# A change to a kernel

A Trainium2 kernel in raw Bass. Each change is traced through the code before it is run; then its result is given, and at the end why.

## The inputs

From the reference program:

~~~python
D_MODEL = 1024
BATCH = 1
SEQ = 256
DEPTH = 1
GRID_W = 64
CTX_LEN = 256
HEAD_DIM = 64
ROPE_THETA = 10000.0
NORM_EPS = 1e-6
Q_BLOCK = 128
DIFF_HEADS = 4
DIFF_V_DIM = 2 * HEAD_DIM
DIFF_WIDTH = DIFF_HEADS * DIFF_V_DIM
GQA_Q_HEADS = 8
GQA_KV_HEADS = 2
GQA_GROUP = GQA_Q_HEADS // GQA_KV_HEADS
GQA_WIDTH = GQA_Q_HEADS * HEAD_DIM
MIX_WIDTH = DIFF_WIDTH + GQA_WIDTH
GQA_KV_WIDTH = GQA_KV_HEADS * HEAD_DIM
IN_COLS = 3 * DIFF_WIDTH + GQA_WIDTH + 2 * GQA_KV_WIDTH
_IN_SPLITS = (DIFF_WIDTH, 2 * DIFF_WIDTH, 3 * DIFF_WIDTH,
              3 * DIFF_WIDTH + GQA_WIDTH, 3 * DIFF_WIDTH + GQA_WIDTH + GQA_KV_WIDTH)
PEER_HEADS = 8
PEER_N_KEYS = 128
PEER_N_EXPERTS = PEER_N_KEYS * PEER_N_KEYS
PEER_QUERY_DIM = 256
PEER_HALF = PEER_QUERY_DIM // 2
PEER_TOPK = 16
PEER_CHUNK = 128
CONV_WIDTH = 512
CONV_K = 31
HGRN_HEADS = 4
HGRN_DK = 128
HGRN_DV = 128
HGRN_KW = HGRN_HEADS * HGRN_DK
HGRN_VW = HGRN_HEADS * HGRN_DV
CHUNK = 64
MEM_LEN = 256
XA_HEADS = 4
TOP_K = 2
def setup_inputs(seed=0):
    out = dict(first_inputs(seed))
    for name, value in second_inputs(seed + 1).items():
        if name != "x":
            out[name + "_2"] = value
    return out
def setup_inputs(seed=0):
    import zlib
    import numpy as np
    out = dict(_drawn_inputs(seed))
    spreads = {}
    factors = {'norm1_g': 5.014,
     'norm2_g': 5.535,
     'diff_lq1': 8.0,
     'diff_subln_g': 2.946,
     'gqa_q_norm_g': 8.0,
     'gqa_k_norm_g': 8.0,
     'norm_mix_g_2': 3.256,
     'conv_ln_g_2': 25.837,
     'conv_ln_b_2': 28.834,
     'hgrn_onorm_g_2': 7.222,
     'norm_xa_g_2': 8.0,
     'norm_mem_g_2': 4.026,
     'router_group_b_2': 64.0,
     'router_expert_b_2': 29.304,
     'final_norm_g_2': 7.861,
     'diff_lq2': 2.9,
     'conv_b_2': 8.0,
     'norm_ffn_g_2': 8.0,
     'router_group_w_2': 2.99,
     'router_expert_w_2': 2.887,
     'moe_w_gate_2': 2.777}
    for name, (base, spread) in spreads.items():
        noise = np.random.default_rng([zlib.crc32(name.encode()), seed]).standard_normal(out[name].shape)
        drawn = base * np.exp(spread * noise) if base else spread * noise
        out[name] = jnp.asarray(drawn.astype(out[name].dtype))
    for name, factor in factors.items():
        out[name] = (out[name] * factor).astype(out[name].dtype)
    return out
~~~

## The kernel

This version passes the check below. Parts that the changes do not touch are left out, as marked.

~~~python
import math
from contextlib import ExitStack
import numpy as np
import concourse.bass as bass
from concourse import mybir
F32 = mybir.dt.float32
F32R = mybir.dt.float32r
U32 = mybir.dt.uint32
I32 = mybir.dt.int32
ALU = mybir.AluOpType
ACT = mybir.ActivationFunctionType
AX = mybir.AxisListType.X
P = 128
D = 1024
KT = D // P
T = 256
TT = T // P
HD = 64
NH_DIFF = 4
EPS = 1e-6
LAMBDA_INIT = 0.8 - 0.6 * math.exp(-0.3 * 0)
UNIT = 1024
RING = 4
PH, PKEYS, PTOP = 8, 128, 16
# ... lines 25 to 30 left out
BLOCKS = 2 * PH * PTOP
STAGES = TT * PH
# ... lines 33 to 36 left out
EARLY = 8
FIRST_TILE, LAST_TILE, BOTH = (0,), (1,), (0, 1)
QUERIES = [(n, FIRST_TILE) for n in range(EARLY)] + [(8, BOTH), (9, BOTH), (6, LAST_TILE), (10, BOTH), (7, LAST_TILE), (11, BOTH),
# ... lines 40 to 117 left out
def base(name):
    return BASE[name]
def build(nc, t):
    ctx = ExitStack()
    with ctx:
# ... lines 123 to 128 left out
        def S(name):
            name = FAMILY.get(name, name)
            if name not in sems:
                sems[name] = ctx.enter_context(nc.semaphore(name))
            return sems[name]
        def three(ap, n):
            return ap.rearrange("p (a b) -> p a b", a=n)
        def wide(ap, n):
            return ap.unsqueeze(1).broadcast_to([P, n, ap.shape[1]])
        def each(ap, n):
            return ap.unsqueeze(2).broadcast_to([P, ap.shape[1], n])
# ... lines 140 to 142 left out
        X = sb("X", KT * T)
        H = sb("H", KT * T)
        ring = sb("ring", RING * 2 * UNIT)
        big = sb("big", P * T)
        misc = sb("misc", 2300 + 4096)
        small, work = misc[:, 0:2300], misc[:, 2300:6396]
        bank = [ctx.enter_context(nc.psum_tensor(f"bank{i}", [P, 512], F32)) for i in range(8)]
# ... lines 150 to 152 left out
        def v(name, i=0, n=1):
            a, _ = VEC[name]
            return vec[:, a + i:a + i + n]
        def area(start, cols):
            return big[:, start:start + cols]
        ident, ones, halves, swap = cst("ident"), cst("ones"), cst("halves"), cst("swap")
        Xv, Hv = three(X[:], KT), three(H[:], KT)
        mod3 = three(modT[:], 48)
# ... lines 161 to 187 left out
        early = [area(17408, UNIT), area(6528, UNIT), area(7552, UNIT), small[:, 700:1724], area(10240, UNIT), area(11264, UNIT),
                 area(14848, UNIT), area(15872, UNIT)]
# ... lines 190 to 194 left out
        mod_in = (misc[:, 252:2300], misc[:, 4348:6396])
# ... lines 196 to 217 left out
        digit_u, digit = three(small[:, 508:540].bitcast(U32), 2), three(small[:, 540:572], 2)
        sif, ids = three(small[:, 572:604], 2), three(small[:, 604:636], 2)
        rows_f = small[:, 636:652]
# ... lines 221 to 234 stand in the diff
        up = area(0, 4 * (CONV_K - 1 + T)).rearrange("p (c t) -> p c t", c=4)
        cv = area(1152, 1024).rearrange("p (c t) -> p c t", c=4)
        caT = three(area(2176, 1024), 4)
# ... lines 238 to 254 left out
        w_hi = [split_parts[:, a:a + UNIT] for a in (4096, 5120)]
        first_parts = [nc.alloc_sbuf_tensor_at(f"first{i}_parts", [P, cols], F32R, offset=place_of[where] + 4 * a).ap()
                       for i, (where, a, cols) in enumerate((("big", 17408, 2048), ("H", 0, 2048), ("big", 19456, 4096),
# ... lines 258 to 265 left out
        fg_mix = small[:, 660:668]
# ... lines 267 to 281 left out
        slot_at += [[H[:], work[:, 2048:4096]], [X[:], work[:, 0:2048]]]
# ... lines 283 to 365 left out
        def _(sp):
            def load_pair(n, src):
                s = n % RING
                sp.dma_start(ring[:, s * 2 * UNIT:(s + 1) * 2 * UNIT], src).then_inc(S(f"ring_full{s}"), 16)
# ... lines 370 to 410 left out
            sp.wait_ge(S(f"gathered{(BLOCKS - 1) % GATHERS}"), 16 * ((BLOCKS - 1) // GATHERS + 1))
# ... lines 412 to 414 left out
            for m in range(RING, PAIRS2):
# ... lines 416 to 424 left out
                if m == 32:
                    sp.dma_start(ffn_g, t["ffn_g"].broadcast_to([P, D])).then_inc(S("router_in"), 16)
# ... lines 427 to 462 left out
            sp.dma_start(fin_g, t["final_g"].broadcast_to([P, D])).then_inc(S("final_in"), 16)
# ... lines 464 to 482 left out
        def _(pool):
# ... lines 484 to 489 left out
            for b in range(BLOCKS):
                if b % PTOP == 0:
                    pool.wait_ge(S("rows_ready"), b // PTOP + 1)
                if b >= GATHERS:
                    pool.wait_ge(S("block_done"), b - GATHERS + 1)
# ... lines 495 to 497 left out
        def _(act):
            chain = [0]
            def link(ins):
                chain[0] += 1
                ins.then_inc(S("act_own"), 1)
                act.wait_ge(S("act_own"), chain[0])
# ... lines 504 to 511 left out
            act.activation(sq[:, :, T:2 * T], Xv, ACT.Square).then_inc(S("sq1_ready"), 1)
            act.wait_ge(S("ctx_in"), 16)
            act.activation(sq[:, :, 0:T], ctxT, ACT.Square).then_inc(S("sq1_ready"), 1)
            act.wait_ge(S("ss1_ready"), base("ss1_ready") + 1)
            act.wait_ge(S("eps_ready"), base("eps_ready") + 1)
            act.activation(rs1, bank[6][:], ACT.Sqrt, scale=1.0 / D, bias=eps).then_inc(S("std1_ready"), 1)
            for n in range(4):
                first_done(act, "mod", 4 * n + 3)
                act.activation(mod_rows[:, n * 512:(n + 1) * 512], bank[n][:], ACT.Copy).then_inc(S("mod_rows_taken"), 1)
            act.wait_ge(S("gs1_ready"), base("gs1_ready") + 1)
            for k in range(KT):
                act.wait_ge(S("normed1"), k + 1)
                act.activation(hAll[:, k, 0:T], hAll[:, k, 0:T], ACT.Identity, scale=gs_c[:, k:k + 1],
                               bias=mod3[:, k, 1:2]).then_inc(S("h_ctx_ready"), 1)
# ... lines 526 to 529 left out
            for half in range(2):
                c = slice(4 * half, 4 * half + 4)
                act.activation(hAll_hi[:, c, :], hAll[:, c, :], ACT.Copy).then_inc(S("hAll_hi_ready"), 1)
            def lead_in(m):
# ... lines 534 to 538 left out
                act.activation(high_of(m), split_unit(m), ACT.Copy).then_inc(S("in_hi_ready"), 1)
            dst = {"dk": lambda i: dkT[:, i, :], "gk": lambda i: gkT, "dq": lambda i: dqT[:, i, :],
                   "gq": lambda i: gqT[:, i, :], "gv": lambda i: gvs, "dv": lambda i: dvs[:, 2 * (i % 2):2 * (i % 2) + 2, 2 * P * (i // 2):2 * P * (i // 2 + 1)]}
            for n, (what, i) in enumerate(W_IN_UNITS):
# ... lines 543 to 546 left out
                act.activation(dst[what](i), src, ACT.Copy).then_inc(S("win_taken"), 1)
                if n in (6, 7, 8, 9, 10, 12):
                    lead_in((6, 7, 8, 9, 10, 12).index(n))
                if (what, i) == ("gk", 0):
                    act.wait_ge(S("win_taken"), n + 1)
                    act.activation(sq[:, 0, :], gkT, ACT.Square).then_inc(S("sqg_ready"), 1)
                if what == "gq":
                    act.wait_ge(S("win_taken"), n + 1)
                    act.activation(sq[:, 2 + i // 2, (i % 2) * T:(i % 2 + 1) * T], gqT[:, i, :], ACT.Square).then_inc(S("sqg_ready"), 1)
                if n in (8, 14, 15):
                    j = (8, 14, 15).index(n)
                    act.wait_ge(S("ssg_ready"), base("ssg_ready") + j + 1)
                    act.activation((rsk, rsg[:, 0:512], rsg[:, 512:1024])[j], bank[6][:], ACT.Sqrt, scale=1.0 / HD,
                                   bias=eps).then_inc(S("stdg_ready"), 1)
                if n == 13:
                    act.wait_ge(S("rest_summed"), 1)
                    act.activation(rest_rows, bank[7][:], ACT.Copy).then_inc(S("rest_rows_taken"), 1)
            set_table(ACT.Exp)
            act.wait_ge(S("rest_summed"), 2)
            act.activation(rest_rows, bank[7][:], ACT.Copy).then_inc(S("rest_rows_taken"), 1)
            def exps(i):
                slot = P_slot(i)
                for r in range(2):
# ... lines 570 to 573 left out
                    act.activation(Pb[:, slot, r, :], bank[score_bank(i, r)][:], ACT.Exp, scale=HD ** -0.5,
                                   bias=nmx[:, c:c + 1], accum_out=rsum[:, c:c + 1]).then_inc(S("exp_ready"), 1)
# ... lines 576 to 582 left out
            def square_od(tt):
                act.wait_ge(S("o_taken"), 8 * tt + 4)
                act.activation(sqo, oT[:, tt, 0:4, :].rearrange("p a b -> p (a b)"), ACT.Square).then_inc(S(("sqo_ready", "sqo1_ready")[tt]), 1)
            def root_od0():
                act.wait_ge(S("sso_ready"), base("sso_ready") + 1)
                act.activation(rs_od, bank[0][:], ACT.Sqrt, scale=1.0 / P, bias=eps).then_inc(S("stdo_ready"), 1)
            def root_od1():
                act.wait_ge(S("sso1_ready"), base("sso1_ready") + 1)
                act.activation(rs_od, bank[2][:], ACT.Sqrt, scale=1.0 / P, bias=eps).then_inc(S("stdo1_ready"), 1)
            def square_x1(ks):
                for k in ks:
                    act.wait_ge(S("x1_ready"), base("x1_ready") + k + 1)
                    act.activation(sq2[0][:, k, :], Xv[:, k, 0:P], ACT.Square).then_inc(S("sq2_ready"), 1)
            def square_x1_last():
                act.wait_ge(S("x1_ready"), base("x1_ready") + 16)
                act.activation(sq2[1], Xv[:, :, P:T], ACT.Square).then_inc(S("sq2b_ready"), 1)
            def root_x1(tt):
                name = ("ss2_ready", "ss2b_ready")[tt]
                act.wait_ge(S(name), base(name) + 1)
                act.activation(rs2, bank[7 - tt][:, 0:P], ACT.Sqrt, scale=1.0 / D, bias=eps).then_inc(
                    S(("std2_ready", "std2b_ready")[tt]), 1)
            def shift_h2(tt):
                for k in range(KT):
                    act.wait_ge(S("h2_scaled"), 8 * tt + k + 1)
                    h = Hv[:, k, tt * P:(tt + 1) * P]
                    act.activation(h, h, ACT.Identity, bias=mod3[:, 24 + k, 0:1]).then_inc(S("h2_ready"), 1)
            def take_query(m):
                n, tiles = QUERIES[m]
# ... lines 611 to 616 left out
                act.activation(qh[:, m % 2, of(tiles)], bank[4][:, of(tiles)], ACT.Copy).then_inc(S("qh_ready"), 1)
            def take_scores(m):
                n, tiles = QUERIES[m]
# ... lines 620 to 624 left out
                for tt in tiles:
                    ins = act.activation((sc[:, n % 2, :], sc1[:, n, :])[tt], bank[4][:, T + tt * P:T + tt * P + P], ACT.Copy)
                ins.then_inc(S("sc_ready"), 1)
            def take_x_pairs(tt, bs):
                for b in bs:
                    act.wait_ge(S("x_pairs_turned"), 4 * tt + b + 1)
                    act.activation(x_pairs[tt][:, b // 2, (b % 2) * 512:(b % 2 + 1) * 512], bank[2 * tt + b % 2][:], ACT.Copy).then_inc(S("x_pairs_ready"), 1)
            def take_gate(s):
                act.wait_ge(S("gate_turned"), s + 1)
                a = PTOP * (s % 2)
                act.activation(gate_r[:, a:a + PTOP].rearrange("p (j g) -> p g j", g=2),
                               bank[7][:, 32:48].rearrange("p (g j) -> p g j", g=2), ACT.Copy).then_inc(S("gate_taken"), 1)
            def gate_exp(s):
                act.wait_ge(S("best_ready"), s + 1)
                act.activation(gate[:, s % 2, :], best[:, s % 2, :], ACT.Exp, bias=gmax[:, s % 2:s % 2 + 1],
                               accum_out=gsum[:, s % 2:s % 2 + 1]).then_inc(S("gate_exp"), 1)
            def take_kv(u):
                what, i = ("xk", u) if u < 8 else ("xv", u - 8)
                first_done(act, what, i)
                if what == "xk":
                    ins = act.activation(xkT[:, i, :], bank[5][:, 0:T], ACT.Copy)
                else:
                    ins = act.activation(xv[:, :, i * P:(i + 1) * P], three(bank[5][:, 0:T], TT), ACT.Copy)
                ins.then_inc(S("kv_taken"), 1)
            def weigh(b):
                c = slice(b % 32, b % 32 + 1)
                act.wait_ge(S("dot_ready"), b + 1)
                link(act.activation(acts[:, c], dots[:, c], ACT.Gelu))
                if b % PTOP == 0:
                    act.wait_ge(S("gate_taken"), b // PTOP + 1)
                link(act.activation(weights[:, c], acts[:, c], ACT.Copy, scale=gate_r[:, c]))
# ... lines 656 to 665 stand in the diff
                    take_PT(i - 2)
            square_od(0)
            take_PT(6)
            exps(8)
# ... lines 670 to 673 left out
            set_table(ACT.Sqrt)
# ... lines 675 to 692 left out
            for b in range(BLOCKS):
# ... lines 694 to 705 left out
                if s + 1 < STAGES:
# ... lines 707 to 723 left out
                if s == 6:
                    if c == 5:
                        act.wait_ge(S("mem_in"), base("mem_in") + 16)
                        act.activation(sqm, memn, ACT.Square).then_inc(S("sqm_ready"), 1)
                    if c == 11:
                        act.wait_ge(S("ssm_ready"), base("ssm_ready") + 1)
                        act.activation(rsm, bank[5][:, 0:T], ACT.Sqrt, scale=1.0 / D, bias=eps).then_inc(S("stdm_ready"), 1)
                if s in KV_STAGES and c in [2 * q + 2 for q in KV_PAIRS]:
# ... lines 732 to 746 stand in the diff
                    "gc": lambda i: (gcs[:, i, :], ACT.Sigmoid), "gr": lambda i: (grs[:, i, :], ACT.Sigmoid),
                    }
            def take2(units):
# ... lines 750 to 754 left out
            act.wait_ge(S("H3_ready"), base("H3_ready") + KT)
            act.activation(h_hi, Hv, ACT.Copy).then_inc(S("h3_hi_ready"), 1)
            def lead2(m):
# ... lines 758 to 761 left out
                act.activation(w_hi[m % 2], second_unit(n), ACT.Copy).then_inc(S("w2_hi_ready"), 1)
# ... lines 763 to 770 left out
            for lev in range(LEVELS + 2):
                if lev <= LEVELS:
                    act.wait_ge(S("dist_ready"), lev + 1)
                    act.activation(DE, DE, ACT.Exp).then_inc(S("decay_ready"), 1)
                if lev == 0:
# ... lines 776 to 782 stand in the diff
                    for m in range(PARTS[lev - 1], PARTS[lev]):
                        take2(BETWEEN[m:m + 1])
                        lead2(m + 2)
            act.wait_ge(S("cross_mm"), base("cross_mm") + 1)
            act.activation(cross, three(bank[7][:], 4), ACT.Copy).then_inc(S("cross_ready"), 1)
            for n in range(2):
                act.wait_ge(S("rec_ready"), n + 1)
                o_ = och[:, 2 * n:2 * n + 2, :].rearrange("p h t -> p (h t)")
                act.activation(o_, bank[6 + n][:], ACT.Copy)
                act.activation(sqh[:, 2 * n:2 * n + 2, :].rearrange("p h t -> p (h t)"), bank[6 + n][:], ACT.Square).then_inc(S("sqh_ready"), 1)
            act.wait_ge(S("conv_centred"), base("conv_centred") + 1)
            act.activation(sqc, cv, ACT.Square).then_inc(S("sqc_ready"), 1)
            take2([("gr", 4)])
            act.wait_ge(S("varc_ready"), base("varc_ready") + 1)
            act.activation(rstdc, bank[5][:, 0:T], ACT.Sqrt, scale=1.0 / CC, bias=eps).then_inc(S("stdc_ready"), 1)
            for n in range(2):
                act.wait_ge(S("ssh_ready"), base("ssh_ready") + n + 1)
                act.activation(rsh[:, n * 512:(n + 1) * 512], bank[6 + n][:], ACT.Sqrt, scale=1.0 / P, bias=eps).then_inc(S("stdh_ready"), 1)
            act.wait_ge(S("ms2_taken"), base("ms2_taken") + 1)
            act.activation(rs2n, rs2n, ACT.Sqrt, scale=1.0 / D, bias=eps).then_inc(S("std2n_ready"), 1)
            take2([("gr", 5)])
            act.wait_ge(S("conv_normed"), base("conv_normed") + 1)
            for i in range(4):
                act.activation(cv[:, i, :], cv[:, i, :], ACT.Silu, scale=v("conv_ln_g", i), bias=v("conv_ln_b", i)).then_inc(S("conv_act"), 1)
            act.wait_ge(S("conv_act"), 4)
            act.activation(cv_hi, cv, ACT.Copy).then_inc(S("cv_hi_ready"), 1)
            take2([("gr", i) for i in (6, 7)])
            for n in range(2):
                act.wait_ge(S("och_normed"), 2 * n + 2)
                act.activation(och_hi[:, 2 * n:2 * n + 2, :], och[:, 2 * n:2 * n + 2, :], ACT.Copy).then_inc(S("och_hi_ready"), 1)
            set_table(ACT.Sqrt)
            for m in range(18, 22):
                lead2(m)
            for i in range(4):
                lead2(22 + i)
                act.wait_ge(S("merged"), i + 1)
                act.activation(mix_hi[:, 2 * i:2 * i + 2, :], gcs[:, 2 * i:2 * i + 2, :], ACT.Copy).then_inc(S("mix_hi_ready"), 1)
            for k in range(KT):
# ... lines 821 to 823 left out
                act.activation(sqn[:, k, :], Xv[:, k, :], ACT.Square).then_inc(S("sqn_ready"), 1)
                act.activation(h_hi[:, k, :], Xv[:, k, :], ACT.Copy, scale=v("norm_xa_g", k)).then_inc(S("h4_hi_ready"), 1)
# ... lines 826 to 828 left out
            act.activation(rsn, bank[6][:, 0:T], ACT.Sqrt, scale=1.0 / D, bias=eps).then_inc(S("stdn_ready"), 1)
            def x_exp(h):
                act.wait_ge(S("xmax_ready"), base("xmax_ready") + h + 1)
                for qt in range(TT):
                    c = 2 * h + qt
                    ins = act.activation(xP[:, h, qt, :], bank[4 + h % 2][:, qt * T:(qt + 1) * T], ACT.Exp, scale=1.0 / 16.0,
                                         bias=xnmx[:, c:c + 1], accum_out=xrs[:, c:c + 1])
                ins.then_inc(S("xexp_ready"), 1)
            def take_xPT(h):
                act.wait_ge(S("xPT_mm"), h + 1)
                act.activation(xPT[:, h, :, :].rearrange("p k q -> p (k q)"), bank[6 + h % 2][:], ACT.Copy).then_inc(S("xPT_ready"), 1)
# ... lines 840 to 843 left out
            def take_values(h):
                act.wait_ge(S("xpv_ready"), base("xpv_ready") + h + 1)
                act.activation(h_hi[:, 2 * h:2 * h + 2, :], three(second_bank("xq", 4 + h)[:], 2), ACT.Copy).then_inc(S("xo_hi_ready"), 1)
# ... lines 847 to 863 left out
            def take_turned(half, sums):
                act.wait_ge(S("x_turned"), half + 1)
                for tt in range(TT):
                    act.activation(junk5[:, 2 * half + tt, :], x_turned[2 * tt + half], ACT.Square, accum_out=sums[:, tt:tt + 1]).then_inc(S("ss5_tok"), 1)
            def copy_turned(half):
                if half == 1:
                    act.wait_ge(S("h_tok_ready"), base("h_tok_ready") + 2)
                for tt in range(TT):
                    act.activation(x_tok[:, tt, half * 512:(half + 1) * 512], x_turned[2 * tt + half], ACT.Copy).then_inc(S("x_tok_ready"), 1)
# ... lines 873 to 877 left out
            for tt in range(TT):
                act.wait_ge(S("ss5_tok"), 3 + tt)
                act.activation(ss5[:, tt:tt + 1], second5[:, tt:tt + 1], ACT.Sqrt, scale=1.0 / D, bias=bias5[:, tt:tt + 1]).then_inc(S("std5_ready"), 1)
# ... lines 881 to 895 left out
            def take_y(q):
                act.wait_ge(S("down_mm"), q + 1)
                act.wait_ge(S("selT_ready"), q + 1)
                for b in range(2):
                    nc.scalar.activation(y_hi[:, 512 * b:512 * (b + 1)], bank[6 + b][:], ACT.Copy, scale=w_slot).then_inc(S("y_hi_ready"), 1)
# ... lines 901 to 909 left out
            for tt in range(TT):
                act.wait_ge(S("x5_ready"), base("x5_ready") + tt + 1)
                act.activation(hg_spent[:, tt * 512:(tt + 1) * 512], x5[:, tt, 0:512], ACT.Square, accum_out=fin_part[:, tt:tt + 1]).then_inc(S("part5_ready"), 1)
                act.wait_ge(S("part5_ready"), base("part5_ready") + tt + 1)
                act.activation(fin_part[:, tt:tt + 1], fin_part[:, tt:tt + 1], ACT.Identity, scale=1.0 / D, bias=eps).then_inc(S("part5_scaled"), 1)
            for tt in range(TT):
                if tt == 0:
                    act.wait_ge(S("ss5_first"), 1)
                else:
                    act.wait_ge(S("x5_ready"), base("x5_ready") + tt + 3)
                    act.activation(hg_spent[:, tt * 512:(tt + 1) * 512], x5[:, tt, 512:1024], ACT.Square, accum_out=ss5[:, tt:tt + 1]).then_inc(S("ss5_ready"), 1)
                    act.wait_ge(S("ss5_ready"), base("ss5_ready") + 1)
                act.wait_ge(S("part5_scaled"), base("part5_scaled") + tt + 1)
                act.activation(ss5[:, tt:tt + 1], ss5[:, tt:tt + 1], ACT.Sqrt, scale=1.0 / D, bias=fin_part[:, tt:tt + 1]).then_inc(S("std6_ready"), 1)
        @block.tensor
        def _(pe):
# ... lines 926 to 959 left out
            def sum_rest(half):
                pe.wait_ge(S("mod_pair_done"), 8 * half + 8)
# ... lines 962 to 969 left out
            def turn_rest(half):
                pe.wait_ge(S("rest_rows_taken"), half + 1)
# ... lines 972 to 983 left out
            for what, i in W_IN_UNITS:
# ... lines 985 to 1025 left out
                if n_win == 7:
# ... lines 1027 to 1031 left out
                    nc.tensor.matmul(bank[6][:], halves, sq[:, 0, :], start=True, stop=True).then_inc(S("ssg_ready"), 1)
# ... lines 1033 to 1036 left out
                if n_win in (14, 15):
# ... lines 1038 to 1040 left out
                    nc.tensor.matmul(bank[6][:], halves, sq[:, 2 + g, :], start=True, stop=True).then_inc(S("ssg_ready"), 1)
# ... lines 1042 to 1092 left out
            def sum_od0():
                pe.wait_ge(S("sqo_ready"), base("sqo_ready") + 1)
                pe.wait_ge(S("exp_ready"), base("exp_ready") + 14)
                nc.tensor.matmul(bank[0][:], ones, sqo, start=True, stop=True).then_inc(S("sso_ready"), 1)
            def sum_od1():
                pe.wait_ge(S("exp_ready"), base("exp_ready") + 32)
                pe.wait_ge(S("sqo1_ready"), base("sqo1_ready") + 1)
                nc.tensor.matmul(bank[2][:], ones, sqo, start=True, stop=True).then_inc(S("sso1_ready"), 1)
# ... lines 1101 to 1137 left out
            def query(m):
# ... lines 1139 to 1145 left out
                if m >= 1:
                    pe.wait_ge(S("sc_ready"), m)
# ... lines 1148 to 1163 left out
            def turn_x_pairs(tt, bs):
                for b in bs:
                    g, half = b // 2, b % 2
# ... lines 1167 to 1174 left out
            def turn_picks(picks, at):
                of_pair = picks.rearrange("p (j i) -> p i j", i=2)
                for g in range(2):
                    a = at + g * PTOP // 2
                    for i in range(2):
                        last = nc.tensor.matmul(bank[7][HALF * i:HALF * (i + 1), a:a + PTOP // 2], ident[:, HALF * g:HALF * (g + 1)],
                                                of_pair[:, i, :], start=True, stop=True)
                return last
            def turn_rows(s):
                pe.wait_ge(S("rows_f_ready"), s + 1)
                if s >= 1:
                    pe.wait_ge(S("gate_taken"), s)
# ... lines 1187 to 1191 left out
            def add_pair(p):
                tt = p // (BLOCKS // 4)
                at_tile = p % (BLOCKS // 4)
# ... lines 1195 to 1197 left out
                for half in range(2):
                    a = UNIT + 512 * half
                    for g in range(2):
                        b = 2 * p + g
                        last = nc.tensor.matmul(bank[2 * tt + half][HALF * g:HALF * (g + 1), :], diag[:, b % DIAGS, :],
                                                gathered[b % GATHERS][:, a:a + 512], start=(at_tile == 0), stop=(at_tile == BLOCKS // 4 - 1))
                last.then_inc(S("block_done"), 2)
            def sum_mem():
                pe.wait_ge(S("sqm_ready"), base("sqm_ready") + 1)
                for k in range(KT):
                    last = nc.tensor.matmul(bank[5][:, 0:T], ones, sqm[:, k, :], start=(k == 0), stop=(k == KT - 1))
                last.then_inc(S("ssm_ready"), 1)
            def kv(u):
# ... lines 1211 to 1213 left out
                else:
                    pe.wait_ge(S("kv_taken"), u)
                if u < 8:
                    for k in range(KT):
                        last = nc.tensor.matmul(bank[5][:, 0:T], w[:, k, :], memn[:, k, :], start=(k == 0), stop=(k == KT - 1))
                else:
                    for tt in range(TT):
                        for k in range(KT):
# ... lines 1222 to 1232 stand in the diff
                    transposes(i - 2)
                if i == 1:
                    turn_rest(1)
# ... lines 1236 to 1261 left out
            for p in range(BLOCKS // 2):
                s, q = p // HALF_PAIRS, p % HALF_PAIRS
                if s + 1 < STAGES:
# ... lines 1265 to 1283 left out
                if (s, q) in ((7, 2), (7, 4)):
                    turn_x_pairs(1, range(0, 2) if q == 2 else range(2, 4))
                if (s, q) == (6, 4):
                    sum_mem()
# ... lines 1288 to 1306 stand in the diff
                n = at2[0]
                assert SECOND[n] == (what, i)
                at2[0] += 1
                if n % 2 == 0:
# ... lines 1311 to 1388 left out
                                pe.wait_ge(S(ready), base(ready) + k + 1)
                            last = nc.tensor.matmul(b[:, 0:T], w[:, k, :], rhs[:, k, :], start=(k == 0), stop=(k == KT - 1))
                    last.then_inc(S("second_unit_done"), 1)
            project([("ca", 0)], Hv, "H3_ready")
# ... lines 1393 to 1399 stand in the diff
                if lev <= LEVELS:
                    pe.wait_ge(S("qke_ready"), lev + 1)
                if lev == LEVELS:
                    for h in range(4):
# ... lines 1404 to 1416 left out
                if lev < 2:
                    project([("i", 2 * lev), ("i", 2 * lev + 1)], Hv)
# ... lines 1419 to 1433 left out
            for i in range(4):
                last = nc.tensor.matmul(bank[4][:, 0:T], ones, cv[:, i, :], start=(i == 0), stop=(i == 3))
            last.then_inc(S("meanc_ready"), 1)
            project([("gr", 4)], Hv)
            pe.wait_ge(S("sqc_ready"), base("sqc_ready") + 1)
            for i in range(4):
                last = nc.tensor.matmul(bank[5][:, 0:T], ones, sqc[:, i, :], start=(i == 0), stop=(i == 3))
            last.then_inc(S("varc_ready"), 1)
            for n in range(2):
                pe.wait_ge(S("sqh_ready"), base("sqh_ready") + n + 1)
                nc.tensor.matmul(bank[6 + n][:], ones, sqh[:, 2 * n:2 * n + 2, :].rearrange("p h t -> p (h t)"),
                                 start=True, stop=True).then_inc(S("ssh_ready"), 1)
            project([("gr", i) for i in range(5, 8)], Hv)
# ... lines 1447 to 1559 left out
            nc.tensor.matmul(bank[4][:, 64:96], ones, chosen[:, 1, :], start=False, stop=True).then_inc(S("places_mm"), 1)
# ... lines 1561 to 1657 left out
        def _(dve):
            chain = [0]
            def link(ins):
                chain[0] += 1
                ins.then_inc(S("dve_own"), 1)
                dve.wait_ge(S("dve_own"), chain[0])
# ... lines 1664 to 1689 left out
            for k in range(KT):
                dve.tensor_scalar(hAll[:, k, T:2 * T], hAll[:, k, T:2 * T], gs_x[:, k:k + 1], mod3[:, k, 0:1],
                                  ALU.mult, ALU.add).then_inc(S("h_x_ready"), 1)
# ... lines 1693 to 1712 left out
            def rope(x, n):
# ... lines 1714 to 1721 left out
                dve.tensor_tensor(x, rt[:, 0, 0:n, :], rt[:, 1, 0:n, :], ALU.add).then_inc(S("rope_done"), 1)
# ... lines 1723 to 1757 left out
            def take_rest(half):
                dve.wait_ge(S("rest_turned"), half + 1)
# ... lines 1760 to 1782 left out
            def normalise(i):
# ... lines 1784 to 1787 left out
                if not item(i)[2]:
                    dve.tensor_scalar(b, b, rinv[:, c + 1:c + 2], lam, ALU.mult, ALU.mult).then_inc(S("P2_scaled"), 1)
                    dve.wait_ge(S("P2_scaled"), i + 1 if i < 8 else i - 3)
                    dve.scalar_tensor_tensor(a, a, rinv[:, c:c + 1], b, ALU.mult, ALU.add).then_inc(S("P_ready"), 1)
# ... lines 1792 to 1804 left out
            def add_out(tt, ns):
                for n in ns:
# ... lines 1807 to 1811 left out
                    dve.scalar_tensor_tensor(x, out_place(tt, n), mod3[:, 16 + n, 0:1], x,
                                             ALU.mult, ALU.add).then_inc(S("x1_ready"), 1)
            def scale_h2(tt):
# ... lines 1815 to 1820 left out
                for k in range(KT):
                    dve.scalar_tensor_tensor(Hv[:, k, a], Xv[:, k, a], gs2[:, k:k + 1], rs2, ALU.mult, ALU.mult).then_inc(S("h2_scaled"), 1)
# ... lines 1823 to 1828 left out
            def top_keys(s, d):
                tt, n = s // PH, 2 * (s % PH) + d
                dve.wait_ge(S("sc_ready"), STEP_OF[n, tt] + 1)
# ... lines 1832 to 1836 left out
            def expert_rows(s):
# ... lines 1838 to 1849 left out
                dve.scalar_tensor_tensor(rows_f, ids[:, 0, :], float(PKEYS), ids[:, 1, :], ALU.mult, ALU.add).then_inc(S("rows_f_ready"), 1)
# ... lines 1851 to 1860 left out
            def dot(b):
                if b % (BLOCKS // 2) == 0:
                    dve.wait_ge(S("x_pairs_ready"), 4 * (b // (BLOCKS // 2)) + 4)
# ... lines 1864 to 1875 left out
            for i in range(8):
                if i == 2:
                    link(take_rest(1))
                    link(dve.tensor_scalar(gs2, mod3[:, 32:40, 0], 1.0, None, ALU.add))
# ... lines 1880 to 1901 left out
            dve.tensor_tensor(pair_ident, ident[:, 0:HALF], ident[:, HALF:P], ALU.add).then_inc(S("pair_ident_ready"), 1)
# ... lines 1903 to 1911 left out
            for b in range(BLOCKS):
                s, c = b // PTOP, b % PTOP
                if s + 1 < STAGES:
# ... lines 1915 to 1923 left out
                        normalise_gate(s + 1)
                if (s, c) == (1, 9):
                    normalise_od(1)
                if (s, c) == (2, 10):
# ... lines 1928 to 1933 stand in the diff
                if c % 2 == 1 and b // 2 - 1 in ATTEND_AT:
                    u = ATTEND_AT[b // 2 - 1]
                    take_o(u - 3)
                    if u < 16:
                        maxima(u)
# ... lines 1939 to 1959 stand in the diff
            dve.memset(KE, 0.0)
            dve.memset(scT, 0.0)
            dve.memset(up[:, :, 0:CONV_K - 1], 0.0)
            dve.wait_ge(S("h3_hi_ready"), base("h3_hi_ready") + 1)
            dve.tensor_tensor(h_lo, Hv, h_hi, ALU.subtract).then_inc(S("h3_lo_ready"), 1)
            dve.wait_ge(S("lb_ready"), base("lb_ready") + 1)
            link(dve.tensor_scalar(lb1, lb, -1.0, 1.0, ALU.mult, ALU.add))
# ... lines 1967 to 1980 left out
            for i in range(4):
                ins = dve.tensor_scalar(ff[:, i, :], ff[:, i, :], lb1[:, i:i + 1], lb[:, i:i + 1], ALU.mult, ALU.add)
            ins.then_inc(S("f_ready"), 1)
            dve.wait_ge(S("f_ready"), base("f_ready") + 1)
            dve.tensor_scalar(kk, ff, -1.0, 1.0, ALU.mult, ALU.add).then_inc(S("kk_ready"), 1)
            some_taps(TAPS_EARLY[2])
            dve.wait_ge(S("logf_ready"), base("logf_ready") + 1)
            for i in range(4 * TT):
                ins = dve.tensor_tensor_scan(cum[:, i * P:(i + 1) * P], ones, DE[:, i * P:(i + 1) * P], 0.0, ALU.mult, ALU.add)
# ... lines 1990 to 2001 left out
            for lev in range(LEVELS + 1):
                half = 1 << lev
                a, b = ([x.rearrange("p (m z n) -> p m z n", z=2, n=half)[:, :, z, :] for x in (cum, DE, QE, KE, kkf, qqf)]
# ... lines 2005 to 2007 left out
                ref = cum0[:, :, half - 1:half].broadcast_to([P, 4 * T // (2 * half), half])
# ... lines 2009 to 2068 left out
            for i in range(4):
# ... lines 2070 to 2072 left out
                for k in (2 * i, 2 * i + 1):
                    dve.scalar_tensor_tensor(Xv[:, k, :], Xv[:, k, :], v("final_norm_g", k), rs2n, ALU.mult, ALU.mult).then_inc(S("x2n_ready"), 1)
            for i in range(4):
# ... lines 2076 to 2078 left out
                dve.tensor_tensor(gcs[:, 2 * i:2 * i + 2, :], gcs[:, 2 * i:2 * i + 2, :], grs[:, 2 * i:2 * i + 2, :], ALU.add).then_inc(S("merged"), 1)
# ... lines 2080 to 2085 left out
            dve.tensor_tensor(r_w, r_w, each(v("norm_ffn_g", 0, 8), 36), ALU.mult).then_inc(S("router_scaled"), 1)
            for i in range(8):
                second_done(dve, "mix", i)
                dve.tensor_tensor(Xv[:, i, :], second_bank("mix", i)[:, 0:T], Xv[:, i, :], ALU.add).then_inc(S("x3_ready"), 1)
                dve.wait_ge(S("h4_hi_ready"), base("h4_hi_ready") + i + 1)
                dve.wait_ge(S("x3_ready"), base("x3_ready") + i + 1)
                dve.scalar_tensor_tensor(h_lo[:, i, :], Xv[:, i, :], v("norm_xa_g", i), h_hi[:, i, :], ALU.mult, ALU.subtract).then_inc(S("h4_lo_ready"), 1)
# ... lines 2093 to 2107 left out
            def x_normalise(h):
# ... lines 2109 to 2111 left out
                dve.tensor_tensor(xP[:, h, :, :], xP[:, h, :, :], each(xri[:, c], T), ALU.mult).then_inc(S("xP_ready"), 1)
# ... lines 2113 to 2132 left out
            for i in range(8):
                second_done(dve, "xo", i)
                dve.tensor_tensor(Xv[:, i, :], second_bank("xo", i)[:, 0:T], Xv[:, i, :], ALU.add).then_inc(S("x4_ready"), 1)
# ... lines 2136 to 2147 left out
                if i == 6:
                    dve.wait_ge(S("ss5_tok"), 2)
                    dve.tensor_scalar(bias5, first5, 1.0 / D, EPS, ALU.mult, ALU.add).then_inc(S("bias5_ready"), 1)
# ... lines 2151 to 2187 left out
            dve.scalar_tensor_tensor(eid, gif.broadcast_to([P, TT, TOP_K]), float(PER_GROUP), eif, ALU.mult, ALU.add).then_inc(S("eid_ready"), 1)
# ... lines 2189 to 2271 left out
def lay_out(inputs):
# ... lines 2273 to 2351 left out
    for lev in range(LEVELS):
        half = 1 << lev
# ... lines 2354 to 2372 left out
~~~

## The check

Each version is built for the chip and then run in the instruction-level simulator with its race detector on. The run must end, and the outputs must be finite and agree with the reference within bounds. A version can fail by a data race, a semaphore race, a deadlock, NaN or inf, wrong values, a read of memory that it has not written, or a refusal by the build. The simulator fills memory that was never written with NaN and refuses most reads of bytes that still belong to an earlier tile. The race detector takes semaphore waits and drains, with what follows from them, as order. Queue order serves between TensorE's matmuls and transposes, except in the row-tile case below; on another engine it does not order a compute instruction's write after an earlier compute instruction's read, whatever the distance. It also counts as data races, when nothing orders them, two engines on one PSUM bank and 32-partition quadrant, reads included; two matmuls from different row tiles of one tiling mode into one bank and quadrant; and two Pool instructions in which different Q7 cores both read or both write the same 16 partitions, the cores being counted from each operand's start partition. A wait on an engine's compute instruction covers its earlier compute instructions. Most reads of SBUF or PSUM bytes last written under another tensor's name are refused, padding included.

## Change 1, to the kernel above

~~~diff
--- before.py
+++ after.py
@@ -221,14 +221,14 @@
         pair_ident = small[:, 140:140 + HALF]
         gmax, gsum = small[:, 104:106], small[:, 120:122]
         x_pairs = [three(a, 2) for a in (work[:, 2048:4096], area(10240, 2048))]
-        y_rows = three(H[:], TT)
+        y_rows = [H[:, 0:UNIT], area(4480, UNIT)]
         gathered = [area(18432 + 2 * UNIT * i, 2 * UNIT) for i in range(GATHERS)]
         ring_parts, big_parts = (
             nc.alloc_sbuf_tensor_at(f"{name}_parts", [P, cols], F32R, offset=place_of[name]).ap()
             for name, cols in (("ring", RING * 2 * UNIT), ("big", P * T)))
-        fg2, gain2 = three(misc[:, 700:1724], KT), small[:, 650:658]
+        fg2, gain2 = three(misc[:, 700:1724], KT), small[:, 668:676]
         zeros = small[:, 136:648]
-        sqx = three(area(18432, 2048), KT)
+        sqx0, sqx1 = three(H[:, UNIT:2 * UNIT], KT), three(area(18432, UNIT), KT)
         rsx = area(13440, 256)
         rs2n = area(18048, 256)
         eps2 = small[:, 659:660]
@@ -656,10 +656,10 @@
                 if b >= DIAGS:
                     act.wait_ge(S("block_done"), b - DIAGS + 1)
                 act.activation(diag[:, b % DIAGS, :], pair_ident, ACT.Copy, scale=weights[:, c]).then_inc(S("diag_ready"), 1)
-            def take_y(tt):
+            def take_y(tt, halves):
                 act.wait_ge(S("block_done"), BLOCKS // 2 * (tt + 1))
-                for half in range(2):
-                    act.activation(y_rows[:, tt, half * 512:(half + 1) * 512], bank[2 * tt + half][:], ACT.Copy).then_inc(S("y_rows_ready"), 1)
+                for half in halves:
+                    act.activation(y_rows[tt][:, half * 512:(half + 1) * 512], bank[2 * tt + half][:], ACT.Copy).then_inc(S("y_rows_ready"), 1)
             for i in range(8):
                 exps(i)
                 if i >= 2:
@@ -732,15 +732,22 @@
                     take_kv(kv)
                     kv += 1
                 if (s, c) == (PH, 4):
-                    take_y(0)
+                    take_y(0, range(2))
+                if (s, c) == (PH + 1, 0):
+                    act.wait_ge(S("x2_first_ready"), KT)
+                    act.activation(sqx0, Xv[:, :, 0:P], ACT.Square).then_inc(S("sqx_first_ready"), 1)
+                if (s, c) == (PH + 1, 6):
+                    act.wait_ge(S("ssx_first_ready"), 1)
+                    act.activation(rs2n[:, 0:P], bank[6][:, P:T], ACT.Copy)
+                    act.activation(rsx[:, 0:P], bank[6][:, 0:P], ACT.Sqrt, scale=1.0 / D, bias=eps2).then_inc(S("stdx_first_ready"), 1)
                 weigh(b)
-            take_y(1)
+            take_y(1, (0,))
             set_table(ACT.Sqrt)
             for k in range(KT):
                 act.wait_ge(S("x2_ready"), base("x2_ready") + k + 1)
-                act.activation(sqx[:, k, :], Xv[:, k, :], ACT.Square).then_inc(S("sqx_ready"), 1)
+                act.activation(sqx1[:, k, :], Xv[:, k, P:T], ACT.Square).then_inc(S("sqx_ready"), 1)
             act.wait_ge(S("ssx_ready"), base("ssx_ready") + 1)
-            act.activation(rsx, bank[1][:, 0:T], ACT.Sqrt, scale=1.0 / D, bias=eps2).then_inc(S("stdx_ready"), 1)
+            act.activation(rsx[:, P:T], bank[1][:, 0:P], ACT.Sqrt, scale=1.0 / D, bias=eps2).then_inc(S("stdx_ready"), 1)
             out2 = {"f": lambda i: (ff[:, i, :], ACT.Sigmoid), "q": lambda i: (qq[:, i, :], ACT.Silu),
                     "i": lambda i: (vi[:, :, i * P:(i + 1) * P], ACT.Copy), "ca": lambda i: (caT[:, i, :], ACT.Copy),
                     "cg": lambda i: (sgate[:, i, :], ACT.Sigmoid), "g": lambda i: (gg[:, i, :], ACT.Silu),
@@ -776,7 +783,7 @@
                     lead2(0)
                     lead2(1)
                     act.wait_ge(S("ms2_ready"), base("ms2_ready") + 1)
-                    act.activation(rs2n, bank[6][:, 0:T], ACT.Copy).then_inc(S("ms2_taken"), 1)
+                    act.activation(rs2n[:, P:T], bank[6][:, 0:P], ACT.Copy).then_inc(S("ms2_taken"), 1)
                 if lev in (1, 2):
                     take2([("i", 2 * lev - 2), ("i", 2 * lev - 1)])
                 if lev >= 1:
@@ -1222,11 +1229,25 @@
                             last = nc.tensor.matmul(bank[5][:, tt * P:(tt + 1) * P], memn[:, k, tt * P:(tt + 1) * P], w[:, k, :],
                                                     start=(k == 0), stop=(k == KT - 1))
                 last.then_inc(S("first_unit_done"), 1)
-            def turn_y(tt):
-                pe.wait_ge(S("y_rows_ready"), 2 * tt + 2)
+            def turn_first_y():
+                pe.wait_ge(S("y_rows_ready"), 2)
                 for n in range(8):
-                    a = (n % 2) * T + tt * P
-                    nc.tensor.transpose(bank[4 + n // 2][:, a:a + P], y_rows[:, tt, n * P:(n + 1) * P], ident).then_inc(S("y_turned"), 1)
+                    nc.tensor.transpose(bank[n // 4][:, (n % 4) * P:(n % 4 + 1) * P], y_rows[0][:, n * P:(n + 1) * P], ident).then_inc(S("y_turned"), 1)
+            def sum_first_x2():
+                pe.wait_ge(S("fg2_ready"), base("fg2_ready") + 1)
+                pe.wait_ge(S("sqx_first_ready"), 1)
+                for k in range(KT):
+                    nc.tensor.matmul(bank[6][:, 0:P], fg2[:, k, :], sqx0[:, k, :], start=(k == 0), stop=(k == KT - 1))
+                for k in range(KT):
+                    last = nc.tensor.matmul(bank[6][:, P:T], ones, sqx0[:, k, :], start=(k == 0), stop=(k == KT - 1))
+                last.then_inc(S("ssx_first_ready"), 1)
+            def turn_last_y():
+                pe.wait_ge(S("y_rows_ready"), 3)
+                for n in range(8):
+                    if n == 4:
+                        pe.wait_ge(S("y_half_ready"), 1)
+                    a = (n % 2) * T
+                    nc.tensor.transpose(bank[4 + n // 2][:, a:a + P], y_rows[1][:, n * P:(n + 1) * P], ident).then_inc(S("y_turned"), 1)
             for i in range(9):
                 scores(i)
                 if i >= 2:
@@ -1288,19 +1309,21 @@
                 if s in KV_STAGES and q in KV_PAIRS:
                     kv(kvs)
                     kvs += 1
+                if (s, q) == (PH, 4):
+                    turn_first_y()
+                if (s, q) == (PH + 1, 1):
+                    sum_first_x2()
                 add_pair(p)
                 if p in QUERY_AT:
                     key_scores(QUERY_AT[p])
-                if p == BLOCKS // 2 - 2:
-                    pe.wait_ge(S("sc_ready"), len(QUERIES))
-                    pe.wait_ge(S("kv_taken"), 16)
-                    pe.wait_ge(S("gate_taken"), STAGES)
-                    turn_y(0)
-            turn_y(1)
-            pe.wait_ge(S("fg2_ready"), base("fg2_ready") + 1)
+            pe.wait_ge(S("sc_ready"), len(QUERIES))
+            pe.wait_ge(S("kv_taken"), 16)
+            pe.wait_ge(S("gate_taken"), STAGES)
+            pe.wait_ge(S("stdx_first_ready"), 1)
+            turn_last_y()
             for k in range(KT):
                 pe.wait_ge(S("sqx_ready"), base("sqx_ready") + k + 1)
-                last = nc.tensor.matmul(bank[1][:, 0:T], fg2[:, k, :], sqx[:, k, :], start=(k == 0), stop=(k == KT - 1))
+                last = nc.tensor.matmul(bank[1][:, 0:P], fg2[:, k, :], sqx1[:, k, :], start=(k == 0), stop=(k == KT - 1))
             last.then_inc(S("ssx_ready"), 1)
             at2 = [0]
             def take2(what, i):
@@ -1393,7 +1416,7 @@
             project([("cg", 0)] + [(w, i) for i in range(1, 4) for w in ("ca", "cg")], Hv)
             project([(w, i) for w in ("f", "q") for i in range(4)], Hv)
             for k in range(KT):
-                last = nc.tensor.matmul(bank[6][:, 0:T], ones, sqx[:, k, :], start=(k == 0), stop=(k == KT - 1))
+                last = nc.tensor.matmul(bank[6][:, 0:P], ones, sqx1[:, k, :], start=(k == 0), stop=(k == KT - 1))
             last.then_inc(S("ms2_ready"), 1)
             qe, ke = (x.rearrange("p (h t n) -> p h t n", h=4, t=TT) for x in (QE, KE))
             for lev in range(LEVELS + 2):
@@ -1928,6 +1951,24 @@
                     scale_h2(1)
                 if (s, c) in ((6, 12), (6, 14)):
                     mem_norm(range(0, 4) if c == 12 else range(4, 8))
+                if (s, c) == (PH, 10):
+                    link(dve.tensor_tensor(gain2, v("final_norm_g", 0, 8), v("final_norm_g", 0, 8), ALU.mult))
+                    link(dve.tensor_scalar(gain2, gain2, EPS, None, ALU.add))
+                    dve.memset(eps2, EPS * EPS)
+                    dve.tensor_copy(fg2, each(gain2, P)).then_inc(S("fg2_ready"), 1)
+                    dve.tensor_tensor(fg_mix, v("final_norm_g", 0, 8), v("norm_mix_g", 0, 8), ALU.mult).then_inc(S("fg_mix_ready"), 1)
+                if (s, c) in ((PH, 12), (PH, 14)):
+                    for n in range(0, 4) if c == 12 else range(4, 8):
+                        dve.wait_ge(S("y_turned"), 8 if n >= 4 else 4)
+                        dve.scalar_tensor_tensor(Xv[:, n, 0:P], bank[n // 4][:, (n % 4) * P:(n % 4 + 1) * P], mod3[:, 40 + n, 0:1], Xv[:, n, 0:P],
+                                                 ALU.mult, ALU.add).then_inc(S("x2_first_ready"), 1)
+                if (s, c) == (PH + 1, 10):
+                    dve.wait_ge(S("stdx_first_ready"), 1)
+                    dve.wait_ge(S("fg_mix_ready"), base("fg_mix_ready") + 1)
+                    link(dve.reciprocal(rsx[:, 0:P], rsx[:, 0:P]))
+                if (s, c) in ((PH + 1, 12), (PH + 1, 14)):
+                    for k in range(0, 4) if c == 12 else range(4, 8):
+                        dve.scalar_tensor_tensor(Hv[:, k, 0:P], Xv[:, k, 0:P], fg_mix[:, k:k + 1], rsx[:, 0:P], ALU.mult, ALU.mult)
                 dot(b)
                 if c % 2 == 1:
                     add_out(1, OUT_AT.get(b // 2, ()))
@@ -1939,21 +1980,18 @@
                     if u < 17:
                         normalise(u - 1)
             dve.wait_ge(S("dot_ready"), BLOCKS)
-            link(dve.tensor_tensor(gain2, v("final_norm_g", 0, 8), v("final_norm_g", 0, 8), ALU.mult))
-            link(dve.tensor_scalar(gain2, gain2, EPS, None, ALU.add))
-            dve.memset(eps2, EPS * EPS)
-            dve.tensor_copy(fg2, each(gain2, P)).then_inc(S("fg2_ready"), 1)
-            dve.tensor_tensor(fg_mix, v("final_norm_g", 0, 8), v("norm_mix_g", 0, 8), ALU.mult).then_inc(S("fg_mix_ready"), 1)
+            dve.wait_ge(S("block_done"), BLOCKS)
+            dve.tensor_copy(y_rows[1][:, 512:1024], bank[3][:]).then_inc(S("y_half_ready"), 1)
             for n in range(8):
                 dve.wait_ge(S("y_turned"), 8 + (n | 1) + 1)
-                dve.scalar_tensor_tensor(Xv[:, n, :], bank[4 + n // 2][:, (n % 2) * T:(n % 2 + 1) * T], mod3[:, 40 + n, 0:1], Xv[:, n, :],
+                dve.scalar_tensor_tensor(Xv[:, n, P:T], bank[4 + n // 2][:, (n % 2) * T:(n % 2) * T + P], mod3[:, 40 + n, 0:1], Xv[:, n, P:T],
                                          ALU.mult, ALU.add).then_inc(S("x2_ready"), 1)
             dve.wait_ge(S("stdx_ready"), base("stdx_ready") + 1)
             dve.wait_ge(S("x2_ready"), base("x2_ready") + 8)
             dve.wait_ge(S("fg_mix_ready"), base("fg_mix_ready") + 1)
-            link(dve.reciprocal(rsx, rsx))
+            link(dve.reciprocal(rsx[:, P:T], rsx[:, P:T]))
             for k in range(KT):
-                dve.scalar_tensor_tensor(Hv[:, k, :], Xv[:, k, :], fg_mix[:, k:k + 1], rsx, ALU.mult, ALU.mult).then_inc(S("H3_ready"), 1)
+                dve.scalar_tensor_tensor(Hv[:, k, P:T], Xv[:, k, P:T], fg_mix[:, k:k + 1], rsx[:, P:T], ALU.mult, ALU.mult).then_inc(S("H3_ready"), 1)
             dve.tensor_tensor(lbd, v("lb", 0, 4), v("lb", 4, 4), ALU.subtract).then_inc(S("lbd_ready"), 1)
             dve.wait_ge(S("H3_ready"), base("H3_ready") + KT)
             dve.memset(QE, 0.0)
~~~

### Trace

1. Hunks in order.
 - Layout: `y_rows` becomes `[H[:, 0:UNIT], area(4480, UNIT)]`. `gain2` moves from small 650:658 to 668:676. `sqx` splits into `sqx0` (H 1024:2048) and `sqx1` (big 18432:19456).
 - ACT: `take_y` takes halves. New work at (9,0) and (9,6) uses H, bank 6, `rs2n`, `rsx` and the semaphores `x2_first_ready`, `sqx_first_ready`, `ssx_first_ready`, `stdx_first_ready`. The tail covers the last tile only.
 - ACT lev 0: `rs2n[:, P:T]` comes from bank 6 0:128.
 - PE: `turn_first_y` (banks 0, 1), `sum_first_x2` (bank 6) and `turn_last_y` (banks 4..7) replace `turn_y`. Bank 1 and the later bank 6 sums narrow to 128 columns.
 - DVE: gain, eps2, fg2 and fg_mix move to (8,10). First-tile X2 goes to (8,12) and (8,14), the reciprocal to (9,10), first-tile Hv to (9,12) and (9,14). The tail copies bank 3 and works on P:T.

2. Does first-tile take and turn deadlock? BLOCKS = 256. ACT at b=132 runs `take_y(0, range(2))`, waiting `block_done` 128, which pair 63 supplies. PE at (8,4) is p=68 and waits `y_rows_ready` 2. Before it PE needs diagonals only through block 135. ACT passes c=4 before weighing 132, and 128..131 were weighed already, so the cycle does not form. DVE at b=140 waits `y_turned` 4, then at b=142 waits 8. PE's turn needs dots only through 135, which DVE has issued before 140.

3. Banks 0 and 1 at that moment: tile 0 accumulates in bank[0], bank[1]; tile 1 in bank[2], bank[3]. ACT's two copies finish before the transposes by `y_rows_ready`. DVE reads bank 0 for n=0..3 after 4 turns, while PE may write bank 1, a different bank. For n=4..7 it waits 8. The open groups of tile 1 are in other banks, so their written bits are not cleared.

4. Stage 9. ACT at b=144 waits `x2_first_ready` 8, incremented 4+4 times before dot 142, and squares `Xv[:, :, 0:P]` into `sqx0`, shape [P,8,128]. PE at (9,1), p=73, waits fg2 and `sqx_first_ready`, having needed blocks only through 145; ACT weighs those after b=144's square. ACT at b=150 waits `ssx_first_ready`, whose predecessor is pair 72 (144, 145). DVE at b=154 waits `stdx_first_ready`; ACT needs dots through 149 only. No engine waits on a later item of its waiter.

5. Are two groups in bank 6 legal? Columns 0:128 complete eight matmuls before columns 128:256 start. The PSUM page of the Trainium skill says the first matmul flag clears bits, not data, over the bank. The first sum is finished, so nothing is lost. ACT copies P:T into `rs2n[:, 0:P]` and roots 0:P; the increment on the second instruction covers the first.

6. Who else holds bank 6 in stage 9? Printed loop users are banks 0..3 for accumulation, 4 for queries, 5 for memory and keys, and 7 for turned rows and gates. `root_x1(1)` read bank 6 at tile 1's norm, before tile 1's queries. The attention bank map is left out; tile 1's outputs must precede `scale_h2(1)`, hence stage 9. At the end PE waits `stdx_first_ready` before writing bank 6 again.

7. H lifetime. Passing code already wrote H 0:1024 at (8,4), and Hv's k slices are read together by each query, so the other half holds no remaining query input. `turn_x_pairs(1)` is at stage 7, and DVE and PE pass `x_pairs_ready` for tile 1 at block 128. `Hv[:, k, 0:P]` at (9,12) covers 256k..256k+127: k=0..3 lies over `y_rows[0]`, whose transposes are complete by `y_turned` 8. For k=4..7, at (9,14), it lies over `sqx0`, read by `sum_first_x2`, closed by DVE's `stdx_first_ready` wait at (9,10). Neither area is reused afterwards under its old meaning.

8. X lifetime: `Xv[:, n, 0:P]` changes at (8,12). ACT's `square_x1` and the first norm came long before; `add_out(1, ...)` concerns tile 1. Dots use `x_pairs`. DVE's later read at (9,12) follows its own write through ACT's `x2_first_ready` wait and back through `stdx_first_ready`, so the missing same-engine ordering described on the VectorE page does not bite.

9. small: `rows_f` is 636:652, so old `gain2` at 650:658 would overlap it during the loop; the new 668:676 does not. fg_mix is 660:668 and eps2 659:660, disjoint. `fg2` at misc 700:1724 shares with early[3], a query weight. H was overwritten at (8,4), so all queries were finished by then, and with them that weight's reads. DVE's order after them runs through its (8,10) predecessors, the score waits of `top_keys`. Other tenants of 676:1724, `mod_in` apart, are in omitted lines.

10. eps2: the memset precedes `fg2_ready`; PE waits on that and signals `ssx_first_ready`; ACT then reads eps2. `gain2` steps are linked. Both are ordered.

11. big: `rsx` 13440:13696 and `rs2n` 18048:18304 are now written at stage 9. The latter lies in early[0] (17408:18432), a finished weight. `x_pairs[1]` ends at 12288 and gathers start at 18432, so neither touches 13440. Where `memn`, `xkT` and `xv` lie is left out; that is the largest unseen point. `y_rows[1]` at 4480:5504 is written only after all blocks.

12. Tail. ACT copies bank 2 half after `block_done` 256, making `y_rows_ready` 3. DVE waits 256 and copies bank 3, giving `y_half_ready`. PE turns n=0..3 after 3, and n=4..7 after the DVE copy. DVE's x2 waits are 10 at n=0, 12 at n=2, 16 at n=7; total turns are 8+8=16. Column (n%2)*256 matches on both sides. The PE waits on scores, kv and gate free banks 4, 5 and 7. PE does not need DVE's x2 before its turns, so no cycle.

13. Sums: `sqx1` overwrites gather 0 after every block is done and after `x2_ready`. Bank 1's 128-column sum follows DVE's first-tile read, through ACT's earlier `x2_first_ready`. ACT roots into `rsx[:, P:T]`; DVE inverts only that half. Bank 6 0:128 later fills `rs2n[:, P:T]`; its first half was stored at stage 9. `H3_ready` still reaches KT, and its increments cover the earlier first-tile Hv writes.

14. Semaphores: moved `fg2_ready` and `fg_mix_ready` use `base`. Whether another family member increments between (8,10) and the end is in the omitted table. Printed in-loop `base` users (x1, memory norm) end by stage 6. Five new names are added; the total cannot be formed.

15. Weighing: every printed wait chain closes. The riskiest new access is the (9,14) write of Hv over `sqx0`, closed by `dve.wait_ge(S("stdx_first_ready"), 1)`. What remains is a hidden tenant of 13440 or of small, which would be a race, or a shared semaphore. The forecast is a pass.

Verdict before the run: it passes the check (chance of passing: 77 in 100).

### Result

The version passed the check. It also gave the right result on a Trainium2 chip.

## Why change 1 passed

A near version failed with a data race:

~~~text
PsumBankConflict: PSUM bank conflict (core 0): DVE READ(bank1) and the earlier PE WRITE(bank1) both use PSUM bank 1, partitions 0-31, and nothing orders them: the earlier instruction is PE instruction #1616 and engine DVE is only synchronized with PE instructions through #1613.
Prior Instruction I-6866 :  PE Matmult out=[dt.float32@bank1_set+384:[[512, 128], [1, 128]]] in=[dt.float32@const_set:[[1280, 128], [1, 128]], dt.float32@H_set+896:[[2048, 128], [1, 128]]] start_tensor_calc=True stop_tensor_calc=True is_transpose=True tile_size=(128, 128) tile_position=(0, 0)  update:S[y_turned]++1
[cut]
~~~

From that version to this one:

~~~diff
--- before.py
+++ after.py
@@ -1960,5 +1960,5 @@
                 if (s, c) in ((PH, 12), (PH, 14)):
                     for n in range(0, 4) if c == 12 else range(4, 8):
-                        dve.wait_ge(S("y_turned"), n + 1 if n >= 4 else 4)
+                        dve.wait_ge(S("y_turned"), 8 if n >= 4 else 4)
                         dve.scalar_tensor_tensor(Xv[:, n, 0:P], bank[n // 4][:, (n % 4) * P:(n % 4 + 1) * P], mod3[:, 40 + n, 0:1], Xv[:, n, 0:P],
                                                  ALU.mult, ALU.add).then_inc(S("x2_first_ready"), 1)
~~~

The easiest place to break is the DVE read of the first tile's turned rows. `turn_first_y` puts n = 0..3 in bank 0 and n = 4..7 in bank 1, each transpose adding one to `y_turned`. A read of `bank[n // 4]` is safe only once PE has finished all four writes to that bank, not just the columns being read. The line `dve.wait_ge(S("y_turned"), 8 if n >= 4 else 4)` gives exactly that: 4 closes bank 0, 8 closes bank 1.

The near version waited `n + 1` for the second bank, so n = 4 read after 5 transposes while the other three could still be writing. Its message fits: the PE write is at `bank1_set+384` from `H_set+896`, which is n = 7, the eighth transpose, and DVE is synchronised through #1613, three short of #1616. The read is likely the one for n = 4.

The rule is in the message and in the PSUM page of the Trainium skill: two engines may not touch one bank and quadrant at the same time, even at disjoint columns. On the chip that page gives a collision error and wrong data. The near version's chip behaviour is not run; this version was right on the chip.

The trace in hindsight. The forecast was right. Step 3 decided it: "DVE reads bank 0 for n=0..3 after 4 turns", and "For n=4..7 it waits 8", with bank 1 treated as a whole bank. Step 15 named another access as riskiest, the Hv write over `sqx0`, which also closes.

Steps 6, 9, 11 and 14 rested partly on left-out lines: the attention bank map, tenants of `small`, the place of `memn`, `xkT` and `xv`, and the semaphore family table. The pass settles that none of these made a fault the check sees, and the semaphores fitted the build.

To carry over. When transposes are packed several to a PSUM bank and another engine drains them, check that the first read of each bank waits for the last write to that bank, not only for the columns it reads, or that PE waits for that read before it writes the bank again.
